# A change to a kernel

A Trainium2 kernel in raw Bass. Each change is traced through the code before it is run; then its result is given, and at the end why.

## The inputs

From the reference program:

~~~python
D_MODEL = 1024
BATCH = 1
SEQ = 256
DEPTH = 2
D_MIX = D_MODEL
D_FF = 2816
NORM_EPS = 1e-6
CONV_W = 4
A_WIDTH = 384
A_HEADS = 6
A_HEAD_DIM = A_WIDTH // A_HEADS
LRU_C = 8.0
B_WIDTH = 384
B_HEADS = 6
B_HEAD_DIM = B_WIDTH // B_HEADS
B_GROUPS = 2
B_STATE = 128
B_CHUNK = 128
B_CONV_DIM = B_WIDTH + 2 * B_GROUPS * B_STATE
B_IN = B_WIDTH + B_CONV_DIM + B_HEADS
C_WIDTH = 256
C_GROUPS = 4
C_GROUP_DIM = C_WIDTH // C_GROUPS
C_CHUNK = 128
IN_COLS = 2 * A_WIDTH + B_IN + 2 * C_WIDTH
DEPTH_2 = 1
SSM_WIDTH = D_MODEL // 2
SSM_GROUP = 16
SSM_GROUPS = SSM_WIDTH // SSM_GROUP
SSM_STATE = 64
DT_MIN = 1e-3
DT_MAX = 1e-1
CONV_CH = D_MODEL // 2
CONV_K = 3
HEAD_DIM = 64
N_HEADS = (D_MODEL // 2) // HEAD_DIM
N_KV_HEADS = 2
GQA = N_HEADS // N_KV_HEADS
ATTN_WIDTH = N_HEADS * HEAD_DIM
KV_WIDTH = N_KV_HEADS * HEAD_DIM
CMP_BLOCK = 32
SEL_BLOCK = 64
N_SELECT = 16
WINDOW = 512
CMP_HIDDEN = 256
Q_CHUNK = 64
FORCE_SCORE = 1e4
NSA_BRANCHES = 3
MIX_BRANCHES = 3
RMS_EPS = 1e-6
def setup_inputs(seed=0):
    out = dict(first_inputs(seed))
    for name, value in second_inputs(seed + 1).items():
        if name != "x":
            out[name + "_2"] = value
    return out
def setup_inputs(seed=0):
    import zlib
    import numpy as np
    out = dict(_drawn_inputs(seed))
    spreads = {}
    factors = {'lru_b_r': 26.412,
     'lru_b_i': 8.0,
     'sgu_ln_g': 3.511,
     'sgu_ln_b': 8.0,
     'mix_norm_g_2': 5.507,
     'ssm_lam_re_2': 200.0,
     'q_norm_g_2': 64.0,
     'k_norm_g_2': 64.0,
     'cmp_pe_2': 49.232,
     'ffn_norm_g_2': 45.578,
     'ssm_lam_im_2': 64.0,
     'ssm_b_re_2': 64.0,
     'ssm_b_im_2': 64.0,
     'ssm_c_re_2': 64.0,
     'ssm_c_im_2': 64.0,
     'ssm_d_2': 4.507,
     'ssm_log_dt_2': 64.0,
     'ssm_w_glu_2': 3.823,
     'cmp_w1_2': 4.454,
     'cmp_w2_2': 4.01}
    for name, (base, spread) in spreads.items():
        noise = np.random.default_rng([zlib.crc32(name.encode()), seed]).standard_normal(out[name].shape)
        drawn = base * np.exp(spread * noise) if base else spread * noise
        out[name] = jnp.asarray(drawn.astype(out[name].dtype))
    for name, factor in factors.items():
        out[name] = (out[name] * factor).astype(out[name].dtype)
    return out
~~~

## The kernel

This version passes the check below. Parts that the changes do not touch are left out, as marked.

~~~python
import concourse.bass as bass
from concourse import mybir
from concourse.alu_op_type import AluOpType as ALU
from contextlib import ExitStack
F32 = mybir.dt.float32
F32R = mybir.dt.float32r
ACT = mybir.ActivationFunctionType
AX = mybir.AxisListType
P = 128
S = 256
T = S // P
D = 1024
KD = D // P
FF = 2816
FT = FF // P
CH = 1024
RING = 6
EPS = 1e-6
NEG = -1e30
LAYERS = 2
# ... lines 21 to 24 left out
HD = 64
# ... lines 26 to 37 left out
C_ZDT, C_XBC, C_REC, C_GATE, C_PAD, C_UV, C_OUT = 0, 4, 11, 14, 17, 18, 22
ZDT = BW + HEADS
# ... lines 40 to 51 stand in the diff
LATE = {}
for _i in range(KD):
# ... lines 54 to 58 left out
TWO_PI = 6.283185
# ... lines 60 to 62 left out
    at, out = 0, {}
# ... lines 64 to 71 left out
PF, NPF = columns(("pre_g", KD), ("post_g", D))
PN, NPN = columns(("cw", 12), ("ssm_d", 4), ("lre", 16), ("lim", 16), ("ldt", 16), ("c", 1024), ("q_g", HD),
# ... lines 74 to 79 left out
    def inc(self, ins):
        ins.then_inc(self.sem, 1)
        self.k += 1
    def wait(self, eng, k):
        eng.wait_ge(self.sem, self.base + k)
# ... lines 85 to 103 left out
BANK = {name: k % 4 for k, name in enumerate(BANKED)}
BY_DVE = ["cs", "xtok0", "xtok1"] + [f"csb{h}" for h in range(HEADS)] + ["sgu0", "sgu1"]
# ... lines 106 to 116 stand in the diff
for _r in range(ROUNDS):
    _turn = [f"pt{_r - 1}"] if _r else []
# ... lines 119 to 143 left out
def block_program(nc, stream, x_in, pf_a, pf_b, pm, pm2, out):
    ctx = ExitStack()
    with ctx:
# ... lines 147 to 154 left out
        xn = sb("xn", [P, T, D])
# ... lines 156 to 161 left out
        pfa = sb("pfa", [P, NPF])
        pfb = sb("pfb", [P, NPF])
        par = sb("par", [P, NPM])
        ident = sb("ident", [P, P])
# ... lines 166 to 229 left out
        frac = m1("frac", [P, 2, S])
        v2, g2 = m1("v2", [P, 2, S]), m1("g2", [P, 2, S])
        rotated = m1("rotated", [P, 2, 2, 2, S])
        y5t = m1("y5t", [P, S])
        tokens_f = m1("tokens_f", [P, S])
        identr, maskr = m1("identr", [P, P], F32R), m1("maskr", [P, P], F32R)
# ... lines 236 to 238 left out
        s5p = m1("s5p", [P, 8, 16])
        qk_ms, qk_rstd = m1("qk_ms", [P, 24]), m1("qk_rstd", [P, 24])
        kc_st = m1("kc_st", [P, 2])
        halves = m1("halves", [P, 24])
        magic = m1("magic", [P, 2])
        nm, rs = m1("nm", [P, 2, 2]), m1("rs", [P, 2, 2, 2, 2])
        uT = u32
        gates32 = [pfb[:, j * S:(j + 1) * S] for j in range(4)] + [xn[:, t, j * S:(j + 1) * S] for t in range(T) for j in range(2)]
        gates32 += [pfa[:, j * S:(j + 1) * S] for j in range(4)]
        xc = v2[:, :, :].rearrange("p w (j n) -> p w j n", j=16)
        hid = g2
        minus_cre = par[:, NPN + 4 * S:NPN + 6 * S]
        sq = sm[:, :, :, :].rearrange("p t b n -> p t (b n)")
        vcs = sm[:, 1, :, :].rearrange("p b (h n) -> p (b h) n", h=4)
# ... lines 253 to 264 left out
        consumed = sem("consumed")
# ... lines 266 to 268 left out
        pfa_loaded, pfb_loaded, par_loaded = sem("pfa_loaded"), sem("pfb_loaded"), sem("par_loaded")
# ... lines 270 to 340 left out
        job2, evac2, vec2 = one("job"), one("evac"), one("vec")
# ... lines 342 to 346 left out
        consts2 = sem("consts2")
        block = ctx.enter_context(nc.Block())
        def chunk(tensor, place, c, n=1):
# ... lines 350 to 354 left out
        def split_hi(act, place, cs):
            for c in cs:
                cols = used(place, c)
                act.wait_ge(arrived[place.slot(c)], place.loaded(c))
                act.wait_ge(consumed, place.count(c))
                nc.scalar.activation(chunk(whi, place, c)[:, cols], chunk(raw, place, c)[:, cols], ACT.Copy).then_inc(hi_ready, 1)
        def split_lo(dve, place, cs):
            for c in cs:
                cols = used(place, c)
                dve.wait_ge(hi_ready, place.count(c))
                nc.vector.tensor_tensor(chunk(wlo, place, c)[:, cols], chunk(raw, place, c)[:, cols], chunk(whi, place, c)[:, cols].bitcast(F32),
                                        ALU.subtract).then_inc(lo_ready, 1)
        def split_lo_pool(pool, place, cs):
            pool.wait_ge(lo_ready, place.count(cs[0] - 1))
            for c in cs:
                cols = used(place, c)
# ... lines 371 to 377 left out
        def bc(ap, n):
            return ap.unsqueeze(2).broadcast_to([P, ap.shape[1], n])
# ... lines 380 to 418 left out
        def low(dve, q, g, granules):
            for i in granules:
                dve.wait_ge(xhi_ready, q * 8 + (i + 1))
                for a in range(2):
                    bank, t, k = granule(i, a)
                    ins = nc.vector.scalar_tensor_tensor(out=xlo[:, k, t * P:(t + 1) * P], in0=bank, scalar=g[:, k:k + 1],
# ... lines 425 to 448 left out
        def update(dve, p, t):
            dve.wait_ge(prstd_ready, p * T + (t + 1))
            dve.wait_ge(upd_ready, p * 2 * T + (2 * t + 2))
            for h in range(2):
                nc.vector.scalar_tensor_tensor(out=x[:, t, halves_of(h)], in0=xn[:, t, halves_of(h)], scalar=prstd[:, t:t + 1],
                                               in1=x[:, t, halves_of(h)], op0=ALU.mult, op1=ALU.add).then_inc(x_ready, 1)
# ... lines 455 to 559 left out
        def ffn_pe(pe, n, q, place, turns):
# ... lines 561 to 588 left out
            def down(at, j, c, hidden):
# ... lines 590 to 592 left out
                for t in range(T):
                    for h in range(2):
                        cols = halves_of(h)
# ... lines 596 to 598 left out
            def first_down(at, c, hidden):
# ... lines 600 to 602 left out
                for t in range(T):
                    for h in range(2):
                        cols = halves_of(h)
# ... lines 606 to 640 left out
        def ffn_act(act, n, q, place, following):
            def head(t):
                act.wait_ge(rstd_ready, q * T + (t + 1))
                nc.scalar.activation(sg[:, t, :].rearrange("p (j n) -> p j n", j=2), pairs(W[t][:, :])[:, :, 0, :], ACT.Silu,
                                     scale=xrstd[:, t:t + 1]).then_inc(sg_ready, 1)
# ... lines 646 to 721 left out
        def bank(name, cols=slice(0, 512)):
# ... lines 723 to 738 left out
        def mix_pe(pe, q, r, place, turns):
# ... lines 740 to 742 left out
            def channels(name, c):
                begin(pe, BANKED, name)
                pe.wait_ge(lo_ready, place.count(c))
                hi, lo = chunk(whi, place, c), chunk(wlo, place, c)
                for k in range(KD):
                    m = product(bank(name, slice(0, S)), hi[:, k * P:(k + 1) * P], lo[:, k * P:(k + 1) * P],
                                xhi[:, k, :], xlo[:, k, :], k == 0, k == KD - 1)
                m[-1].then_inc(consumed, 1)
            def tokens(name, t, c, n, at=0, first=False):
                chunks = -(-KD * n // CH)
# ... lines 753 to 811 left out
            for h in range(HEADS):
                g = h // 3
                m_ready.wait(pe, g + 1)
                w, cols = dm[:, g, h % 3], slice(h * HD, (h + 1) * HD)
# ... lines 816 to 845 left out
            for i, k in enumerate(OUT_ORDER[:-HELD]):
# ... lines 847 to 853 left out
                for t in range(T):
                    for h in range(2):
                        cols = slice(h * 512, (h + 1) * 512)
# ... lines 857 to 862 left out
        def mix_act(act, place):
            def emptied(name, ins):
                evac.inc(ins)
                assert BY_ACT[evac.k - 1] == name, name
            def projected(c):
                act.wait_ge(consumed, place.count(c) + RING)
# ... lines 869 to 956 left out
        def mix_dve(dve, place):
            def step(ins):
                vstep.inc(ins)
                vstep.wait(dve, vstep.k)
            def conv(out_, bank_, w, b, done):
                step(nc.vector.tensor_scalar(out_, bank_, w[:, 3:4], b, ALU.mult, ALU.add))
                for late in range(1, 4):
                    ins = nc.vector.scalar_tensor_tensor(out=out_[:, late:], in0=bank_[:, 0:S - late], scalar=w[:, 3 - late:4 - late], in1=out_[:, late:],
# ... lines 965 to 969 left out
            def projected(c):
                dve.wait_ge(consumed, place.count(c) + RING)
            def emptied(name, ins):
                vec.inc(ins)
                assert BY_DVE[vec.k - 1] == name, name
# ... lines 975 to 1003 left out
            for t in range(T):
                ins = nc.vector.scalar_tensor_tensor(out=ad[:, t, :], in0=sp_[:, t * HEADS:(t + 1) * HEADS], scalar=-1.0, in1=ea[:, :], op0=ALU.mult, op1=ALU.mult)
# ... lines 1006 to 1054 left out
            for t in range(T):
                evac.wait(dve, BY_ACT.index(f"uv{t}") + 1)
# ... lines 1057 to 1080 left out
        def bank2(name, cols=slice(0, 512)):
            return W[BANK2[name]][:, cols] if BANK2[name] < SPARE else acc[:, 1, 512:D][:, cols]
        def begin2(pe, name):
            i = BANKED2.index(name)
            before = [other for other in BANKED2[:i] if BANK2[other] == BANK2[name]][-1:]
            if before:
                before = before[0]
                if before in BY_ACT2:
                    evac2.wait(pe, BY_ACT2.index(before) + 1)
                else:
                    vec2.wait(pe, BY_DVE2.index(before) + 1)
        def nkeys(t):
            return (t + 1) * P
        def mix2_pe(pe, q, r, place, turns):
# ... lines 1095 to 1097 left out
            def channels(name, c):
                begin2(pe, name)
                pe.wait_ge(lo_ready, place.count(c))
                hi, lo = chunk(whi, place, c), chunk(wlo, place, c)
                for k in range(KD):
                    m = product(bank2(name, slice(0, S)), hi[:, k * P:(k + 1) * P], lo[:, k * P:(k + 1) * P],
                                xhi[:, k, :], xlo[:, k, :], k == 0, k == KD - 1)
                m[-1].then_inc(consumed, 1)
            def tokens(name, t, c, n, at=0, first=False):
                chunks = -(-KD * n // CH)
                pe.wait_ge(lo_ready, place.count(c + chunks - 1))
# ... lines 1109 to 1129 left out
            for b in range(3):
                channels(f"u{b}", D_U + b)
            begin2(pe, "kv0")
            done("kv0", tokens("kv0", 0, D_KV, 512)[-1])
# ... lines 1134 to 1160 stand in the diff
                for b in range(2):
                    hidden = hidT[:, b, :] if w == 0 else pcT[:, b, :]
# ... lines 1163 to 1169 stand in the diff
                    name = f"qt{t}{b}"
                    begin2(pe, name)
                    for a in range(4):
# ... lines 1173 to 1189 stand in the diff
                for h in range(8):
                    m = nc.tensor.matmul(bank2(f"cs{t}", slice(h * 8, h * 8 + 8)), qT[:, h, t * P:(t + 1) * P], kcT[:, (h // 4) * 8:(h // 4) * 8 + 8], start=True, stop=True)
# ... lines 1192 to 1195 left out
            def scores(r):
                h, t = r // 2, r % 2
                begin2(pe, f"sc{r}")
                if r == 0:
                    masks.wait(pe, 2)
# ... lines 1201 to 1228 left out
            def turn(r):
                t = r % 2
                begin2(pe, f"pt{r}")
                evac2.wait(pe, BY_ACT2.index(f"sc{r}") + 1)
# ... lines 1233 to 1242 left out
            def compressed_values(t):
                begin2(pe, f"co{t}")
                evac2.wait(pe, BY_ACT2.index("pct") + 1)
                vec2.wait(pe, BY_DVE2.index("cmp1") + 1)
                done(f"co{t}", nc.tensor.matmul(bank2(f"co{t}"), pcT[:, t, :], vcs.rearrange("p h n -> p (h n)"), start=True, stop=True))
            def values(r):
                h, t = r // 2, r % 2
                evac2.wait(pe, BY_ACT2.index(f"pt{r}") + 1)
# ... lines 1251 to 1288 left out
            for i in range(KD):
# ... lines 1290 to 1292 left out
                for name, c, left, right in ((f"lin{i}", LATE[f"lin{i}"], (y5hi, y5lo), (y5hi, y5lo)), (f"br{i}", LATE[f"br{i}"], (cvhi, cvlo), (ohi, olo))):
                    begin2(pe, name)
                    pe.wait_ge(lo_ready, place.count(c))
                    if i == 0:
                        y5_split.wait(pe, 4)
                        cv_split.wait(pe, 4)
                        vec2.wait(pe, BY_DVE2.index("ot3") + 1)
# ... lines 1300 to 1305 left out
            for k in range(KD - HELD):
# ... lines 1307 to 1310 left out
                for t in range(T):
                    for h in range(2):
                        cols = slice(h * 512, (h + 1) * 512)
# ... lines 1314 to 1318 left out
            held(pe, place, [D_OUT + KD - HELD + n for n in range(HELD)],
                 lambda n, t: (mxhi[:, KD - HELD + n, t * P:(t + 1) * P], mxlo[:, KD - HELD + n, t * P:(t + 1) * P]),
                 lambda n: mix_lo.wait(pe, KD - HELD + n + 1), turns)
        def mix2_act(act, place):
            def emptied(name, ins):
                evac2.inc(ins)
                assert BY_ACT2[evac2.k - 1] == name, (name, BY_ACT2[evac2.k - 1])
            def projected(c):
                act.wait_ge(consumed, place.count(c) + RING)
# ... lines 1328 to 1340 stand in the diff
                for i in range(2):
                    tab_k.inc(nc.scalar.activation(frac[:, i, :], tokens_f[:, :], ACT.Identity, scale=s5p[:, 2, 2 * g + i:2 * g + i + 1], bias=magic[:, 0:1]))
                tab_k.wait(act, 4 * g + 2)
                for i in range(2):
                    tab_k.inc(nc.scalar.activation(frac[:, i, :], frac[:, i, :], ACT.Identity, bias=magic[:, 1:2]))
            def tables(g):
                o = table[g % 2]
                if g == 1:
                    wc_ready.wait(act, 1)
                frac_ready.wait(act, g + 1)
                if g >= 2:
                    rot_ready.wait(act, 2 * g - 2)
                tab.inc(nc.scalar.activation(o[:, :, 1, :], frac[:, :, :], ACT.Sin, scale=TWO_PI))
                tab.inc(nc.scalar.activation(o[:, :, 0, :], frac[:, :, :], ACT.Sin, scale=TWO_PI / 2))
                tab.wait(act, 4 * g + 2)
# ... lines 1356 to 1366 stand in the diff
            copy("q1", xn[:, 1, 0:512], bank2("q1"))
            split_hi(act, place, range(6, 10))
            for i in range(4):
                w, h = i // 2, i % 2
                projected(D_KVC + i)
                for p in range(2):
                    rows = slice(p * HD, (p + 1) * HD)
                    src = bank2(f"kvc{i}", slice(0, S))[rows].rearrange("d (b j p) -> d j b p", b=8, p=2)[:, :, :, p]
                    ins = nc.scalar.activation(xc[rows, w, :, h * 8:h * 8 + 8], src, ACT.Copy)
                emptied(f"kvc{i}", ins)
                split_hi(act, place, [10 + i])
# ... lines 1378 to 1392 stand in the diff
            projected(D_U3)
            copy("u3", uT[:, 3, :], bank2("u3", slice(0, S)))
            split_hi(act, place, [22])
# ... lines 1396 to 1412 stand in the diff
                if w == 0:
# ... lines 1414 to 1423 stand in the diff
                    copy(f"qt{t}{b}", qT[:, 4 * b:4 * b + 4, t * P:(t + 1) * P], bank2(f"qt{t}{b}")[0:HD].rearrange("p (a n) -> p a n", a=4))
# ... lines 1425 to 1434 stand in the diff
            early(7)
            def turned_back(p):
# ... lines 1437 to 1448 left out
            for r in range(ROUNDS):
# ... lines 1450 to 1457 left out
                if 3 <= r <= 12 and r % 3 == 0:
                    vec2.wait(act, BY_DVE2.index(f"cv{r - 1}") + 1)
# ... lines 1460 to 1491 left out
            for i in range(KD):
# ... lines 1493 to 1508 left out
                projected(c + 1)
                split_hi(act, place, [c + 7])
# ... lines 1511 to 1520 stand in the diff
                pool_step.wait(pool, pool_step.k)
            c4 = par[:, PN["c"]].rearrange("p (r i n) -> p r i n", r=16, i=2)
# ... lines 1523 to 1530 left out
            step(tt(d3, cim, bc(s5p[:, 1, :], 32), ALU.mult))
            step(tt(cim, b3, d3, ALU.add))
# ... lines 1533 to 1538 stand in the diff
                if r >= 2:
                    job2.wait(pool, JOB2[f"y5{r // 2 * 2 - 1}"])
                tt(rotated[:, r % 2, 1, :, :], g2[:, :, :], sinr, ALU.mult)
                rot_ready.inc(tt(rotated[:, r % 2, 0, :, :], g2[:, :, :], cosr, ALU.mult))
        def mix2_dve(dve, place):
            def step(ins):
                vstep2.inc(ins)
                vstep2.wait(dve, vstep2.k)
            def emptied(name, ins):
                vec2.inc(ins)
                assert BY_DVE2[vec2.k - 1] == name, (name, BY_DVE2[vec2.k - 1])
# ... lines 1550 to 1555 stand in the diff
            s5v.wait(dve, 2)
            step(ts(sp(7), sp(6), 1.0 / TWO_PI_EXACT, MAGIC, ALU.mult, ALU.add))
            step(ts(sp(7), sp(7), MAGIC, None, ALU.subtract))
            for part in TWO_PI_PARTS:
# ... lines 1560 to 1578 stand in the diff
            step(tt(sp(5), sp(5), sp(3), ALU.mult))
            step(ts(sp(5), sp(5), 1.0, None, ALU.subtract))
# ... lines 1581 to 1590 left out
            step(tt(sp(1), sp(5), par[:, PN["lim"]], ALU.mult))
            step(tt(sp(0), sp(0), sp(1), ALU.subtract))
# ... lines 1593 to 1623 stand in the diff
                    ins = tt(kb, kb, par[:, PN["k_g"]][:, (b + 1) * HD:(b + 2) * HD].unsqueeze(1).broadcast_to([P, 2, HD]), ALU.mult)
                    if b == 0:
# ... lines 1626 to 1642 stand in the diff
                m3 = cmask[:, t, 0, :].unsqueeze(1).broadcast_to([P, 8, 8])
                o3 = cmask[:, t, 1, :].unsqueeze(1).broadcast_to([P, 8, 8])
# ... lines 1645 to 1662 left out
            def combine(j):
                job2.wait(dve, JOB2[f"pv{4 * j + 3}"])
                evac2.wait(dve, BY_ACT2.index(f"sc{4 * j + 3}") + 1)
                scale = rs[:, j % 2, :, :, :]
# ... lines 1667 to 1674 left out
                if j == 0:
# ... lines 1676 to 1682 stand in the diff
                job2.wait(dve, JOB2[f"sc{r}"])
                if r >= 2:
                    evac2.wait(dve, BY_ACT2.index(f"sc{r - 2}") + 1)
# ... lines 1686 to 1696 left out
            for r in range(ROUNDS):
                vec2.wait(dve, BY_DVE2.index(f"bu{r}") + 1)
# ... lines 1699 to 1712 left out
                if r < 12:
                    j = r // 3
                    if r % 3 == 1:
                        dve.wait_ge(consumed, place.count(D_CONV[r]) + RING)
                        evac2.wait(dve, BY_ACT2.index(f"cv{r - 1}") + 1)
# ... lines 1718 to 1746 left out
            for i in range(KD):
# ... lines 1748 to 1753 left out
                if late:
                    evac2.wait(dve, BY_ACT2.index(f"g{i}2") + 1)
# ... lines 1756 to 1796 left out
        def _(pool):
            nc.gpsimd.memset(ident[:, :], 0.0).then_inc(pads, 1)
# ... lines 1799 to 1802 left out
            nc.gpsimd.affine_select(out=ident[:, :], in_=ident[:, :], compare_op=ALU.not_equal, fill=1.0, base=0, pattern=[[-1, P]], channel_multiplier=1).then_inc(consts, 1)
# ... lines 1804 to 1806 left out
            nc.gpsimd.memset(small[:, 1:2], EPS).then_inc(consts, 1)
# ... lines 1808 to 1835 left out
            nc.gpsimd.memset(y5t[:, 0:P], 0.0).then_inc(pads, 1)
# ... lines 1837 to 1839 left out
            nc.gpsimd.memset(halves[:, :], -0.5).then_inc(pads, 1)
            nc.gpsimd.memset(magic[:, 0:1], MAGIC).then_inc(pads, 1)
            nc.gpsimd.memset(magic[:, 1:2], -MAGIC).then_inc(pads, 1)
            nc.gpsimd.memset(zpad[:, 0:2], 0.0).then_inc(consts2, 1)
            nc.gpsimd.memset(pc[:, :, :, :], 0.0).then_inc(consts2, 1)
            pool.wait_ge(pads, 12)
            nc.gpsimd.tensor_copy(tokens_f[:, :], ints).then_inc(consts2, 1)
            nc.gpsimd.affine_select(out=y5t[:, 0:P], in_=y5t[:, 0:P], compare_op=ALU.is_ge, fill=NEG, base=0, pattern=[[-1, P]], channel_multiplier=1).then_inc(consts2, 1)
            nc.gpsimd.affine_select(out=mask8[:, :], in_=mask8[:, :], compare_op=ALU.is_ge, fill=0.0, base=0, pattern=[[-16, 8]], channel_multiplier=1).then_inc(pads, 1)
            pool.wait_ge(pads, 13)
            nc.gpsimd.affine_select(out=mask8[:, :], in_=mask8[:, :], compare_op=ALU.is_ge, fill=0.0, base=15, pattern=[[16, 8]], channel_multiplier=-1).then_inc(consts2, 1)
            for i, fill in enumerate((NEG, 0.0)):
                nc.gpsimd.affine_select(out=cmask[:, :, i, :], in_=cmask[:, :, i, :], compare_op=ALU.is_ge, fill=fill, base=-31, pattern=[[P, T], [-32, 8]], channel_multiplier=1).then_inc(consts2, 1)
            nc.gpsimd.memset(cst[:, :], 0.0).then_inc(consts2, 1)
# ... lines 1854 to 1857 left out
        def _(act):
# ... lines 1859 to 1864 left out
            act.dma_start(pfa[:, :], pf_a[0]).then_inc(pfa_loaded, 16)
# ... lines 1866 to 1868 left out
            for l in range(LAYERS):
# ... lines 1870 to 1872 left out
                act.dma_start(par[:, :], pm[l]).then_inc(par_loaded, 16)
                act.dma_start(pfb[:, :], pf_b[l]).then_inc(pfb_loaded, 16)
                ffn_act(act, l * 2, l * 3, f1, mx)
                act.wait_ge(par_loaded, (l + 1) * 16)
                mix_enter_act(act, l * 3, l * 3 + 1, par[:, PM["pre_g"]], mx, f1.count(FFN_CHUNKS - 1), 0.5)
                act.dma_start(pfa[:, :], pf_a[l + 1]).then_inc(pfa_loaded, 16)
                mix_act(act, mx)
# ... lines 1880 to 1893 stand in the diff
        @block.vector
        def _(dve):
# ... lines 1896 to 1904 left out
            for l in range(LAYERS):
# ... lines 1906 to 1909 left out
                dve.wait_ge(par_loaded, (l + 1) * 16)
# ... lines 1911 to 1920 left out
                if l == 0:
# ... lines 1922 to 1929 stand in the diff
            split_lo(dve, last_place, [2, 3])
# ... lines 1931 to 1961 left out
def region(w):
    import numpy as np
    k, n = w.shape
    flat = w.reshape(k // P, P, n).transpose(1, 0, 2).reshape(P, -1)
    chunks = -(-flat.shape[1] // CH)
    flat = np.concatenate([flat, np.zeros((P, chunks * CH - flat.shape[1]), w.dtype)], axis=1)
    return flat.reshape(P, chunks, CH).transpose(1, 0, 2)
# ... lines 1969 to 1979 left out
    return (list(region(np.concatenate([z, dt], axis=1))) + [channel_chunks(xbc)[b] for b in XBC_ORDER] + list(channel_chunks(rec))
            + list(channel_chunks(gate)) + [np.zeros((P, CH), w_in.dtype)] + list(region(uv)) + [rows[k] for k in OUT_ORDER])
# ... lines 1982 to 1995 left out
def mix_params(a, l):
    import numpy as np
    parts = [per_partition(a["mix_pre_g"][l]), taps(a["lru_conv_w"][l]), per_partition(a["lru_conv_b"][l]),
# ... lines 1999 to 2003 left out
    return np.concatenate(parts, axis=1)
def mix2_chunks(a):
# ... lines 2006 to 2008 left out
    u, c_b, c_c, c_x, q, kc, vc, ks, vs, kw, vw, ng, mg = np.split(w, cut, axis=1)
# ... lines 2010 to 2017 left out
    chunks = {}
    conv = [v for k in range(4) for v in (c_c[k], c_x[k], c_b[k])]
# ... lines 2020 to 2028 stand in the diff
    for i in range(KD):
        parts += [mg[b * KD + i] for b in range(3) if (i, b) not in EARLY]
# ... lines 2031 to 2035 left out
def mix2_params(a):
# ... lines 2037 to 2045 left out
    parts = [taps(a["conv_w_2"][0]), per_partition(a["ssm_d_2"][0]), states(a["ssm_lam_re_2"][0]),
             states(a["ssm_lam_im_2"][0]), states(np.repeat(a["ssm_log_dt_2"][0], HD)), c.reshape(P, -1), across(a["q_norm_g_2"][0]),
             across(a["k_norm_g_2"][0].reshape(-1)), pe, w2, per_partition(a["ffn_norm_g_2"][0])]
    return np.concatenate(parts, axis=1)
def kernel(**inputs):
# ... lines 2051 to 2054 left out
    parts = []
# ... lines 2056 to 2078 left out
~~~

## The check

Each version is built for the chip and then run in the instruction-level simulator with its race detector on. The run must end, and the outputs must be finite and agree with the reference within bounds. A version can fail by a data race, a semaphore race, a deadlock, NaN or inf, wrong values, a read of memory that it has not written, or a refusal by the build. The simulator fills memory that was never written with NaN and refuses most reads of bytes that still belong to an earlier tile.

## Change 1, to the kernel above

~~~diff
--- before.py
+++ after.py
@@ -40,12 +40,13 @@
 BY_POOL = range(8, C_UV)
 XBC_ORDER = [3, 4, 5, 6, 0, 1, 2]
 OUT_ORDER = [0, 1, 2, 3, 4, 5, 6, 7]
-D_Q, D_KVC, D_NG, D_U, D_KV, D_U3, D_W1, D_EARLY = 0, 4, 8, 9, 12, 16, 17, 25
+D_Q, D_KVC, D_NG, D_U, D_KV, D_U3, D_MIXED = 0, 4, 8, 9, 12, 16, 17
+W1_CHUNK = [D_MIXED + c for c in (0, 1, 3, 4, 6, 7, 9, 10)]
 EARLY = [(i, b) for i in range(KD) for b in range(3)][:17]
-D_ROUNDS = D_EARLY + 8
+D_ROUNDS = D_MIXED + 16
 D_CONV = [D_ROUNDS + c for c in (0, 1, 2, 4, 5, 6, 7, 9, 10, 11, 12, 14)]
 D_B = [D_ROUNDS + c for c in (3, 8, 13, 18)]
-E_CHUNK = [D_EARLY + j for j in range(8)] + [D_ROUNDS + c for c in (15, 16, 17, 19, 20, 21, 22, 23, 24)]
+E_CHUNK = [D_MIXED + c for c in (2, 5, 8, 11, 12, 13, 14, 15)] + [D_ROUNDS + c for c in (15, 16, 17, 19, 20, 21, 22, 23, 24)]
 SPLIT_AFTER = {0: [6], 1: [7], 2: [8], 3: [9, 10], 4: [11], 5: [12], 6: [13], 7: [14, 15], 8: [16], 9: [17],
                10: [18], 11: [19, 20], 12: [21], 13: [22], 14: [23], 15: [24, 25]}
 SPLIT_AFTER = {r: [D_ROUNDS + c for c in cs] for r, cs in SPLIT_AFTER.items()}
@@ -106,11 +107,12 @@
 BY_ACT = [name for name in BANKED[:BANKED.index("sgu0")] if name not in BY_DVE and name[:3] not in ("rec", "xbc")]
 Y_ORDER = ["ya", "ybt0", "ybt1", "ybt2", "yct0", "yct1"]
 ROUNDS = 16
-BANKED2 = (["q0", "q1"] + [f"kvc{i}" for i in range(4)] + ["ng", "u0", "u1", "u2", "kv0", "kv1", "u3", "hid0", "hid1", "e0", "e1",
-           "hidt0", "hidt1", "e2", "cmp0", "cmp1", "e3", "qt00", "qt01", "qt10", "qt11", "kt0", "kt1", "e4", "kct", "e5", "e6", "cs0", "cs1", "e7"])
+BANKED2 = (["q0", "q1"] + [f"kvc{i}" for i in range(4)] + ["ng", "u0", "u1", "u2", "kv0", "kv1", "u3", "hid0", "e0", "e1", "hid1", "e2",
+           "e3", "hidt0", "hidt1", "e4", "cmp0", "cmp1", "e5", "qt00", "qt01", "qt10", "qt11", "kt0", "kt1", "kct", "e6", "cs0", "cs1", "e7"])
 BANK2 = {name: k % 4 for k, name in enumerate(BANKED2)}
 BY_DVE2 = ["cmp1", "cs0", "cs1", "bu0"]
-BY_ACT2 = [name for name in BANKED2 if name not in BY_DVE2]
+BY_ACT2 = BANKED2[:BANKED2.index("hid0")] + ["e0", "hid0", "e1", "e2", "hid1"]
+BY_ACT2 += [name for name in BANKED2[BANKED2.index("e3"):] if name not in BY_DVE2]
 JOBS2 = ["q0", "kv0"] + [name for name in BANKED2[BANKED2.index("hidt0"):] if name[0] != "e"]
 SCORES, INPUTS, TURNED, CHANNEL = [(len(BANKED2) + k) % 4 for k in range(4)]
 SPARE = 4
@@ -1134,27 +1136,31 @@
             begin2(pe, "kv1")
             release(tokens("kv1", 1, D_KV, 512), 4)
             channels("u3", D_U3)
-            for w in range(2):
-                begin2(pe, f"hid{w}")
-                xc_ready.wait(pe, w + 1)
-                for j in range(16):
-                    c = D_W1 + 4 * w + j // 4
+            def early(*js):
+                for j in js:
+                    channels(f"e{j}", E_CHUNK[j])
+            def compress(w, half):
+                if half == 0:
+                    begin2(pe, f"hid{w}")
+                    xc_ready.wait(pe, w + 1)
+                for j in range(8 * half, 8 * half + 8):
+                    c = W1_CHUNK[4 * w + j // 4]
                     pe.wait_ge(lo_ready, place.count(c))
                     at = slice(j % 4 * S, (j % 4 + 1) * S)
                     m = product(bank2(f"hid{w}", slice(0, S))[0:16], xchi[:, w, j, :], xclo[:, w, j, :], chunk(whi, place, c)[:, at], chunk(wlo, place, c)[:, at], j == 0, j == 15)[-1]
                     if j % 4 == 3:
                         m.then_inc(consumed, 1)
-            def early(*js):
-                for j in js:
-                    channels(f"e{j}", E_CHUNK[j])
-            early(0, 1)
+            for w in range(2):
+                for half in range(2):
+                    compress(w, half)
+                    early(2 * w + half)
             for w in range(2):
                 begin2(pe, f"hidt{w}")
                 evac2.wait(pe, BY_ACT2.index(f"hid{w}") + 1)
                 for b in range(2):
                     m = nc.tensor.transpose(bank2(f"hidt{w}", slice(b * 16, b * 16 + 16)), hid[0:16, w, b * P:(b + 1) * P], ident[0:16, 0:16])
                 done(f"hidt{w}", m)
-            early(2)
+            early(4)
             for w in range(2):
                 begin2(pe, f"cmp{w}")
                 evac2.wait(pe, BY_ACT2.index(f"hidt{w}") + 1)
@@ -1163,7 +1169,7 @@
                     m = nc.tensor.matmul(bank2(f"cmp{w}", slice(0, HD))[0:16 if w == 0 else P], hidden, par[:, PN["w2"]][:, (2 * w + b) * HD:(2 * w + b + 1) * HD],
                                          start=b == 0, stop=b == 1)
                 done(f"cmp{w}", m)
-            early(3)
+            early(5)
             qn_ready.wait(pe, T)
             for t in range(T):
                 for b in range(2):
@@ -1173,17 +1179,17 @@
                         h = 4 * b + a
                         m = nc.tensor.transpose(bank2(name, slice(a * P, (a + 1) * P))[0:HD], xn[:, t, h * HD:(h + 1) * HD], ident[:, :])
                     done(name, m)
+            qn_ready.wait(pe, 2 * T)
             for t in range(T):
                 name = f"kt{t}"
                 begin2(pe, name)
                 for a in range(4):
                     m = nc.tensor.transpose(bank2(name, slice(a * P, (a + 1) * P))[0:HD], xn[:, t, 512 + a * HD:512 + (a + 1) * HD], ident[:, :])
                 done(name, m)
-            early(4)
             begin2(pe, "kct")
             kcn_ready.wait(pe, 1)
             done("kct", nc.tensor.transpose(bank2("kct", slice(0, 16))[0:HD], kcn[0:16, :], ident[0:16, 0:16]))
-            early(5, 6)
+            early(6)
             evac2.wait(pe, BY_ACT2.index("kct") + 1)
             for t in range(T):
                 begin2(pe, f"cs{t}")
@@ -1328,13 +1334,6 @@
             def copy(name, o, i):
                 emptied(name, nc.scalar.activation(o, i, ACT.Copy))
             split_hi(act, place, [4, 5])
-            act.wait_ge(par_loaded, 3 * 16)
-            s5a.inc(nc.scalar.activation(s5p[:, 0, :], par[:, PN["ldt"]], ACT.Exp))
-            s5v.wait(act, 2)
-            s5a.inc(nc.scalar.activation(s5p[:, 3, :], s5p[:, 1, :], ACT.Exp))
-            s5v.wait(act, 3)
-            s5a.inc(nc.scalar.activation(s5p[:, 4, :], s5p[:, 2, :], ACT.Sin, scale=TWO_PI))
-            s5a.inc(nc.scalar.activation(s5p[:, 5, :], s5p[:, 2, :], ACT.Sin, scale=TWO_PI / 2))
             def turns(g):
                 if g:
                     tab.wait(act, 4 * g - 2)
@@ -1356,11 +1355,6 @@
                 tab.inc(nc.scalar.activation(o[:, :, 0, :], o[:, :, 0, :], ACT.Square))
                 tab.wait(act, 4 * g + 3)
                 tab.inc(nc.scalar.activation(o[:, :, 0, :], o[:, :, 0, :], ACT.Identity, scale=-2.0, bias=1.0))
-            masks.inc(nc.scalar.activation(identr[:, :], ident[:, :], ACT.Copy))
-            masks.inc(nc.scalar.activation(maskr[:, :], y5t[:, 0:P], ACT.Copy))
-            turns(0)
-            tables(0)
-            turns(1)
             job2.wait(act, JOB2["q0"])
             copy("q0", xn[:, 0, 0:512], bank2("q0"))
             projected(D_Q + 3)
@@ -1378,15 +1372,31 @@
             projected(D_NG)
             emptied("ng", nc.scalar.activation(ngate[:, :], bank2("ng", slice(0, 48)), ACT.Sigmoid))
             split_hi(act, place, [14])
-            for b in range(3):
+            def inputs(b):
                 projected(D_U + b)
                 copy(f"u{b}", uT[:, b, :], bank2(f"u{b}", slice(0, S)))
                 split_hi(act, place, [15 + b])
+            act.wait_ge(par_loaded, 3 * 16)
+            s5a.inc(nc.scalar.activation(s5p[:, 0, :], par[:, PN["ldt"]], ACT.Exp))
+            s5v.wait(act, 2)
+            s5a.inc(nc.scalar.activation(s5p[:, 3, :], s5p[:, 1, :], ACT.Exp))
+            inputs(0)
+            s5v.wait(act, 3)
+            s5a.inc(nc.scalar.activation(s5p[:, 4, :], s5p[:, 2, :], ACT.Sin, scale=TWO_PI))
+            s5a.inc(nc.scalar.activation(s5p[:, 5, :], s5p[:, 2, :], ACT.Sin, scale=TWO_PI / 2))
+            inputs(1)
+            act.wait_ge(consts2, 8)
+            turns(0)
+            inputs(2)
             for w in range(2):
                 xc32.wait(act, w + 1)
                 xcs.inc(nc.scalar.activation(xchi[:, w], xc[:, w], ACT.Copy))
+            masks.inc(nc.scalar.activation(identr[:, :], ident[:, :], ACT.Copy))
+            masks.inc(nc.scalar.activation(maskr[:, :], y5t[:, 0:P], ACT.Copy))
+            tables(0)
             job2.wait(act, JOB2["kv0"])
             copy("kv0", xn[:, 0, 512:], bank2("kv0"))
+            turns(1)
             projected(D_KV + 3)
             copy("kv1", xn[:, 1, 512:], bank2("kv1"))
             split_hi(act, place, range(18, 22))
@@ -1396,17 +1406,19 @@
             evac2.wait(act, evac2.k)
             for b in range(4):
                 ucopy.inc(nc.scalar.activation(y5hi[:, b, :], uT[:, b, :], ACT.Copy))
-            for w in range(2):
-                projected(D_W1 + 4 * w + 3)
-                emptied(f"hid{w}", nc.scalar.activation(hid[0:16, w, :], bank2(f"hid{w}", slice(0, S))[0:16], ACT.Gelu_apprx_tanh))
-                split_hi(act, place, range(D_W1 + 6 + 4 * w, D_W1 + 10 + 4 * w))
             def early(*js):
                 for j in js:
                     projected(E_CHUNK[j])
                     copy(f"e{j}", gates32[j], bank2(f"e{j}", slice(0, S)))
                     if not 8 <= j < 12:
                         split_hi(act, place, [E_CHUNK[j] + 6])
-            early(0, 1)
+            for w in range(2):
+                split_hi(act, place, [c + 6 for c in W1_CHUNK[4 * w:4 * w + 2]])
+                early(2 * w)
+                projected(W1_CHUNK[4 * w + 3])
+                emptied(f"hid{w}", nc.scalar.activation(hid[0:16, w, :], bank2(f"hid{w}", slice(0, S))[0:16], ACT.Gelu_apprx_tanh))
+                split_hi(act, place, [c + 6 for c in W1_CHUNK[4 * w + 2:4 * w + 4]])
+                early(2 * w + 1)
             for w in range(2):
                 job2.wait(act, JOB2[f"hidt{w}"])
                 src = bank2(f"hidt{w}", slice(0, 32)).rearrange("p (b n) -> p b n", b=2)
@@ -1414,10 +1426,10 @@
                     copy("hidt0", hidT[:, :, :], src)
                 else:
                     copy("hidt1", pcT[:, :, :].rearrange("p b (h n) -> p b h n", h=8), src.unsqueeze(2).broadcast_to([P, 2, 8, 16]))
-            early(2)
+            early(4)
             job2.wait(act, JOB2["cmp0"])
             copy("cmp0", kcn[0:16, :], bank2("cmp0", slice(0, HD))[0:16])
-            early(3)
+            early(5)
             for t in range(T):
                 for b in range(2):
                     job2.wait(act, JOB2[f"qt{t}{b}"])
@@ -1425,10 +1437,9 @@
             for t in range(T):
                 job2.wait(act, JOB2[f"kt{t}"])
                 copy(f"kt{t}", kT[:, :, t * P:(t + 1) * P], bank2(f"kt{t}")[0:HD].rearrange("p (a n) -> p a n", a=4))
-            early(4)
             job2.wait(act, JOB2["kct"])
             copy("kct", kcT[:, :], bank2("kct", slice(0, 16))[0:HD])
-            early(5, 6)
+            early(6)
             for t in range(T):
                 csm.wait(act, t + 1)
                 cexp.inc(nc.scalar.activation(ce[:, t], ce[:, t], ACT.Exp))
@@ -1511,10 +1522,11 @@
             mixed_high(KD - 1)
             split_hi(act, place, range(D_PAD + 6, MIX2_CHUNKS + 2))
         def mix2_pool(pool):
+            def mean_pow(out_, in_, n):
+                nrm.inc(nc.gpsimd.tensor_tensor(out_, in_, halves[:, 0:T * n].rearrange("p (t n) -> p t n", t=T), ALU.pow))
+            means, rstds = [v[:, :].rearrange("p (t n) -> p t n", t=T) for v in (qk_ms, qk_rstd)]
             s5m.wait(pool, 1)
-            nrm.inc(nc.gpsimd.tensor_tensor(qk_rstd[:, :], qk_ms[:, :], halves[:, 0:24], ALU.pow))
-            s5m.wait(pool, 2)
-            nrm.inc(nc.gpsimd.tensor_tensor(kc_st[0:16, 1:2], kc_st[0:16, 0:1], halves[0:16, 0:1], ALU.pow))
+            mean_pow(rstds[:, :, 0:8], means[:, :, 0:8], 8)
             coef_ready.wait(pool, 1)
             def step(ins):
                 pool_step.inc(ins)
@@ -1533,6 +1545,10 @@
             step(tt(d3, a3, small[:, 0:1].unsqueeze(2).broadcast_to([P, 16, 32]), ALU.mult))
             step(tt(d3, d3, d3, ALU.add))
             wc_ready.inc(nc.gpsimd.tensor_copy(cre, a3))
+            s5m.wait(pool, 2)
+            mean_pow(rstds[:, :, 8:12], means[:, :, 8:12], 4)
+            s5m.wait(pool, 3)
+            nrm.inc(nc.gpsimd.tensor_tensor(kc_st[0:16, 1:2], kc_st[0:16, 0:1], halves[0:16, 0:1], ALU.pow))
             for r in range(ROUNDS):
                 cosr, sinr = [table[r // 2 % 2][:, r % 2, i, :].unsqueeze(1).broadcast_to([P, 2, S]) for i in range(2)]
                 scanned.wait(pool, 2 * r + 2)
@@ -1550,6 +1566,26 @@
             tt, ts, stt = nc.vector.tensor_tensor, nc.vector.tensor_scalar, nc.vector.scalar_tensor_tensor
             sp = lambda i: s5p[:, i, :]
             split_lo(dve, place, [4, 5])
+            split_lo(dve, place, range(6, 10))
+            def fraction(g):
+                for i in range(2):
+                    tab_k.wait(dve, 4 * g + 4)
+                    step(stt(out=frac[:, i, :], in0=tokens_f[:, :], scalar=s5p[:, 2, 2 * g + i:2 * g + i + 1], in1=frac[:, i, :], op0=ALU.mult, op1=ALU.subtract))
+                frac_ready.inc(ts(frac[:, :, :], frac[:, :, :], 0.5, -0.5, ALU.min, ALU.max))
+            means = qk_ms[:, :].rearrange("p (t n) -> p t n", t=T)
+            def squared(t, cols, heads, at):
+                n = cols.stop - cols.start
+                step(tt(sq[:, t, 0:n], xn[:, t, cols], xn[:, t, cols], ALU.mult))
+                step(nc.vector.tensor_reduce(qk_ms[:, t * 12 + at:t * 12 + at + heads], sq[:, t, 0:n].rearrange("p (h n) -> p h n", h=heads), AX.X, ALU.add))
+            def mean(cols):
+                s5m.inc(ts(means[:, :, cols], means[:, :, cols], 1.0 / HD, EPS, ALU.mult, ALU.add))
+            for t in range(T):
+                evac2.wait(dve, BY_ACT2.index(f"q{t}") + 1)
+                squared(t, slice(0, 512), 8, 0)
+            mean(slice(0, 8))
+            split_lo(dve, place, range(10, 14))
+            split_lo(dve, place, [14])
+            dve.wait_ge(par_loaded, (LAYERS + 1) * 16)
             s5a.wait(dve, 1)
             s5v.inc(tt(sp(6), par[:, PN["lim"]], sp(0), ALU.mult))
             s5v.inc(tt(sp(1), par[:, PN["lre"]], sp(0), ALU.mult))
@@ -1560,19 +1596,13 @@
                 step(stt(out=sp(6), in0=sp(7), scalar=-part, in1=sp(6), op0=ALU.mult, op1=ALU.add))
             step(ts(sp(2), sp(6), 1.0 / TWO_PI_EXACT, 0.5, ALU.mult, ALU.min))
             s5v.inc(ts(sp(2), sp(2), -0.5, None, ALU.max))
-            def fraction(g):
-                for i in range(2):
-                    tab_k.wait(dve, 4 * g + 4)
-                    step(stt(out=frac[:, i, :], in0=tokens_f[:, :], scalar=s5p[:, 2, 2 * g + i:2 * g + i + 1], in1=frac[:, i, :], op0=ALU.mult, op1=ALU.subtract))
-                frac_ready.inc(ts(frac[:, :, :], frac[:, :, :], 0.5, -0.5, ALU.min, ALU.max))
-            s5v.wait(dve, 3)
-            fraction(0)
-            fraction(1)
-            split_lo(dve, place, range(6, 10))
-            for t in range(T):
-                evac2.wait(dve, BY_ACT2.index(f"q{t}") + 1)
-                step(tt(sq[:, t, :], xn[:, t, 0:512], xn[:, t, 0:512], ALU.mult))
-                step(nc.vector.tensor_reduce(qk_ms[:, t * 12:t * 12 + 8], sq[:, t, :].rearrange("p (h n) -> p h n", h=8), AX.X, ALU.add))
+            split_lo(dve, place, [15])
+            nrm.wait(dve, 1)
+            for t in range(T):
+                q3 = xn[:, t, 0:512].rearrange("p (h n) -> p h n", h=8)
+                step(tt(q3, q3, bc(qk_rstd[:, t * 12:t * 12 + 8], HD), ALU.mult))
+                qn_ready.inc(stt(out=q3, in0=q3, scalar=HD ** -0.5, in1=par[:, PN["q_g"]].unsqueeze(1).broadcast_to([P, 8, HD]), op0=ALU.mult, op1=ALU.mult))
+            split_lo(dve, place, [16])
             s5a.wait(dve, 4)
             step(tt(sp(5), sp(5), sp(5), ALU.mult))
             step(ts(sp(5), sp(5), -2.0, 1.0, ALU.mult, ALU.add))
@@ -1593,31 +1623,30 @@
             step(tt(sp(0), sp(0), sp(6), ALU.mult))
             step(ts(sp(5), sp(0), -1.0, None, ALU.mult))
             coef_ready.inc(ts(sp(1), sp(7), -1.0, None, ALU.mult))
-            split_lo(dve, place, range(10, 14))
-            split_lo(dve, place, [14])
-            split_lo(dve, place, range(15, 18))
             for w in range(2):
                 evac2.wait(dve, BY_ACT2.index(f"kvc{2 * w + 1}") + 1)
                 xc32.inc(tt(xc[:, w], xc[:, w], bc(par[:, PN["pe"]][:, w * 16:(w + 1) * 16], 16), ALU.add))
+            dve.wait_ge(consts2, 8)
+            fraction(0)
+            split_lo(dve, place, [17])
             for w in range(2):
                 xcs.wait(dve, w + 1)
                 xc_ready.inc(tt(xclo[:, w], xc[:, w], xchi[:, w].bitcast(F32), ALU.subtract))
-            for t in range(T):
-                evac2.wait(dve, BY_ACT2.index(f"kv{t}") + 1)
-                step(tt(sq[:, t, 0:S], xn[:, t, 512:768], xn[:, t, 512:768], ALU.mult))
-                step(nc.vector.tensor_reduce(qk_ms[:, t * 12 + 8:t * 12 + 12], sq[:, t, 0:S].rearrange("p (h n) -> p h n", h=4), AX.X, ALU.add))
-            s5m.inc(ts(qk_ms[:, :], qk_ms[:, :], 1.0 / HD, EPS, ALU.mult, ALU.add))
+            evac2.wait(dve, BY_ACT2.index("kv0") + 1)
+            squared(0, slice(512, 768), 4, 8)
+            fraction(1)
+            evac2.wait(dve, BY_ACT2.index("kv1") + 1)
+            squared(1, slice(512, 768), 4, 8)
+            mean(slice(8, 12))
             split_lo(dve, place, range(18, 22))
             split_lo(dve, place, [22])
             for b in range(4):
                 ucopy.wait(dve, b + 1)
                 uhl_ready.inc(tt(y5lo[:, b, :], uT[:, b, :], y5hi[:, b, :].bitcast(F32), ALU.subtract))
-            nrm.wait(dve, 1)
-            for t in range(T):
-                q3 = xn[:, t, 0:512].rearrange("p (h n) -> p h n", h=8)
+            split_lo(dve, place, range(23, 26))
+            nrm.wait(dve, 2)
+            for t in range(T):
                 k3 = xn[:, t, 512:768].rearrange("p (h n) -> p h n", h=4)
-                step(tt(q3, q3, bc(qk_rstd[:, t * 12:t * 12 + 8], HD), ALU.mult))
-                step(stt(out=q3, in0=q3, scalar=HD ** -0.5, in1=par[:, PN["q_g"]].unsqueeze(1).broadcast_to([P, 8, HD]), op0=ALU.mult, op1=ALU.mult))
                 step(tt(k3, k3, bc(qk_rstd[:, t * 12 + 8:t * 12 + 12], HD), ALU.mult))
                 for b in range(2):
                     kb = k3[:, 2 * b:2 * b + 2, :]
@@ -1626,17 +1655,17 @@
                         step(ins)
                     else:
                         qn_ready.inc(ins)
-            split_lo(dve, place, range(D_W1 + 6, D_EARLY + 6))
-            split_lo(dve, place, range(D_EARLY + 6, D_EARLY + 8))
+            split_lo(dve, place, range(26, 29))
+            split_lo(dve, place, range(29, E_CHUNK[4] + 7))
             evac2.wait(dve, BY_ACT2.index("cmp0") + 1)
             step(tt(sq[0:16, 0, 0:HD], kcn[0:16, :], kcn[0:16, :], ALU.mult))
             step(nc.vector.tensor_reduce(kc_st[0:16, 0:1], sq[0:16, 0, 0:HD], AX.X, ALU.add))
             s5m.inc(ts(kc_st[0:16, 0:1], kc_st[0:16, 0:1], 1.0 / HD, EPS, ALU.mult, ALU.add))
-            nrm.wait(dve, 2)
+            nrm.wait(dve, 3)
             job2.wait(dve, JOB2["cmp1"])
             emptied("cmp1", tt(vcs, bank2("cmp1", slice(0, HD)).unsqueeze(1).broadcast_to([P, 8, HD]), bc(mask8[:, :], HD), ALU.mult))
             kcn_ready.inc(stt(out=kcn[0:16, :], in0=kcn[0:16, :], scalar=kc_st[0:16, 1:2], in1=par[0:16, PN["k_g"]][:, 0:HD], op0=ALU.mult, op1=ALU.mult))
-            split_lo(dve, place, range(D_EARLY + 8, D_EARLY + 13))
+            split_lo(dve, place, range(E_CHUNK[5] + 6, E_CHUNK[6] + 7))
             for t in range(T):
                 job2.wait(dve, JOB2[f"cs{t}"])
                 c3 = ce[:, t]
@@ -1676,7 +1705,7 @@
                     evac2.wait(dve, BY_ACT2.index("co1") + 1)
                 combined.inc(tt(o, o, four[:, :, :, 0, :], ALU.add))
                 combined.wait(dve, j + 1)
-            split_lo(dve, place, [D_EARLY + 13])
+            split_lo(dve, place, [E_CHUNK[7] + 6])
             def front(r):
                 h, t = r // 2, r % 2
                 nk = nkeys(t)
@@ -1880,14 +1909,14 @@
                 act.wait_ge(pfb_loaded, (l + 1) * 16)
                 ffn_enter_act(act, l * 3 + 1, l * 3 + 2, weights_b, f2, mx.count(MIX_CHUNKS - 1), 1)
                 following = layer_places(1)[0] if l == 0 else mix2_place
+                if l == LAYERS - 1:
+                    act.dma_start(par[:, 0:NPN], pm2).then_inc(par_loaded, 16)
                 ffn_act(act, l * 2 + 1, l * 3 + 2, f2, following)
                 act.wait_ge(pfa_loaded, (l + 2) * 16)
                 if l == 0:
                     ffn_enter_act(act, l * 3 + 2, l * 3 + 3, weights_a, following, f2.count(FFN_CHUNKS - 1), 0.5)
                 else:
                     mix_enter_act(act, l * 3 + 2, l * 3 + 3, weights_a, following, f2.count(FFN_CHUNKS - 1), 0.5)
-            act.dma_start(par[:, 0:NPN], pm2).then_inc(par_loaded, 16)
-            act.wait_ge(consts2, 8)
             mix2_act(act, mix2_place)
             ffn_enter_act(act, None, 7, par[:, PN["ffn_g"]], last_place, None, None)
             ffn_act(act, 4, 7, last_place, None)
@@ -1922,8 +1951,6 @@
                     ffn_enter_dve(dve, l * 3 + 2, l * 3 + 3, pfb[:, PF["post_g"]], weights_a, following, f2.count(FFN_CHUNKS - 1), held_eps)
                 else:
                     mix_enter_dve(dve, l * 3 + 2, l * 3 + 3, LAYERS, pfb[:, PF["post_g"]], weights_a, following, f2.count(FFN_CHUNKS - 1), held_eps)
-            dve.wait_ge(par_loaded, (LAYERS + 1) * 16)
-            dve.wait_ge(consts2, 8)
             mix2_dve(dve, mix2_place)
             g = par[:, PN["ffn_g"]]
             plain_update(dve, 6, 0, FFN3_BASE)
@@ -2020,9 +2047,9 @@
     chunks.update(zip(D_CONV, conv))
     chunks.update(zip(D_B, b))
     parts = list(region(q)) + twice + list(region(ng)) + [u[0], u[1], u[2]] + list(region(np.concatenate([ks, kw, vs, vw], axis=1))) + [u[3]]
-    parts += [c for i in range(2) for c in region(a["cmp_w1_2"][0, i])]
+    chunks.update(zip(W1_CHUNK, [c for i in range(2) for c in region(a["cmp_w1_2"][0, i])]))
     chunks.update(zip(E_CHUNK, [mg[b * KD + i] for i, b in EARLY]))
-    parts += [chunks[c] for c in range(D_EARLY, D_ROUNDS + 25)]
+    parts += [chunks[c] for c in range(D_MIXED, D_ROUNDS + 25)]
     def half(v, i):
         return v[:, i * P:(i + 1) * P].reshape(4, P, P).transpose(1, 0, 2).reshape(P, -1)
     glu, conv_out, w_o = a["ssm_w_glu_2"][0], a["conv_w_out_2"][0], a["nsa_w_o_2"][0]
~~~

### Trace

1. Hunks in order.
   - Constants: `W1_CHUNK` = 17,18,20,21,23,24,26,27; the first eight of `E_CHUNK` = 19,22,25,28,29,30,31,32; `D_ROUNDS` = 17+16 = 33 (formerly 25+8 = 33).
   - `BANKED2`, `BY_ACT2`: new order of PSUM banks and of ACT evacuations.
   - `mix2_pe`: hid halves interleaved with e0..e3; e4 moves before cmp, e5 before qt; a second `qn_ready` wait before kt.
   - `mix2_act`: s5a, turns, tables and masks moved among the u, xc and kv copies; early copies reordered.
   - `mix2_pool`: the pow is split into q, k and kc parts (`s5m` 1,2,3; `nrm` 1,2,3).
   - `mix2_dve`: q norm moved early, k norm later, fractions and `split_lo` ranges moved.
   - Callers: `par` DMA issued before the last layer's `ffn_act`; `par_loaded` and `consts2` waits moved inside.
   - Host: `chunks` filled by `W1_CHUNK`, joined from `D_MIXED`.

2. Does PE consume chunks in stream order? `compress(0,0)` takes 17,18; e0 19; `compress(0,1)` 20,21; e1 22; `compress(1,0)` 23,24; e2 25; `compress(1,1)` 26,27; e3 28; then e4 29, e5 30, e6 31, e7 32. That is monotone, and the host fills the same indices.

3. ACT splits: `range(18, 22)` and 22 come first. w=0 gives 23,24, e0 gives 25, then 26,27, then e1 28; w=1 gives 29,30, e2 31, 32,33, e3 34; e4 35, e5 36, e6 37, e7 38. DVE splits 23–25, 26–28, 29–35 (`E_CHUNK[4] + 7` = 36 exclusive), 36–37 (30+6 to 31+7 exclusive), then `E_CHUNK[7] + 6` = 38. The two lists agree.

4. ACT evacuation order against `BY_ACT2`: the code runs `early(0)`, hid0, `early(1)`, `early(2)`, hid1, `early(3)`. The list has e0,hid0,e1,e2,hid1, then e3,hidt0,hidt1,e4,cmp0,e5,qt.., kt.., kct,e6. These match, so the assert in `emptied` holds here.

5. Can the hid interleave deadlock? Positions: hid0 13 (bank 1), e0 14 (2), e1 15 (3), hid1 16 (0), e2 17 (1), e3 18 (2). e2 needs hid0 evacuated; ACT does that after e0 and chunk 21, which PE has already consumed. e3 needs e0. hid1 needs u3. No cycle appears.

6. Counts on the split norm. DVE `mean(slice(0, 8))` makes `s5m` 1, Pool makes `nrm` 1, and DVE `nrm.wait(dve, 1)` follows. Pool then needs `coef_ready`, which DVE increments before its `nrm.wait(dve, 2)`. `s5m` 2 comes from `mean(slice(8, 12))`, and 3 from kc. `qn_ready` gets T=2 from q and 2 more from k at b==1; PE waits T before qt and 2*T before kt. These agree.

7. DVE, ACT and fractions: `fraction(0)` needs `tab_k` 4 from `turns(0)`, which ACT reaches after `inputs(1)`; that needs u1, whose chunk 10 was split earlier. `tables(0)` needs `frac_ready` 1. `turns(1)` waits `tab` 2, so `frac` has been read by both Sin steps before it is overwritten. `fraction(1)` follows kv0, and ACT issues `turns(1)` after kv0. This chain is free of a cycle.

8. Where do the moved early copies land? `copy(f"e{j}", gates32[j], ...)`. The printed list is `gates32 = [pfb[...] for j in range(4)] + [xn[:, t, j * S:(j + 1) * S] for t in range(T) for j in range(2)]`, then pfa. So e0..e3 go to `pfb`, e4 to `xn[:, 0, 0:256]`, e5 to `xn[:, 0, 256:512]`, e6 to `xn[:, 1, 0:256]`, e7 to `xn[:, 1, 256:512]`. The diff does not touch this list.

9. What lives in those bytes? `copy("q0", xn[:, 0, 0:512], bank2("q0"))`; DVE normalises them in place through `q3`, and PE reads them in `nc.tensor.transpose(..., xn[:, t, h * HD:(h + 1) * HD], ident[:, :])` for h = 4b+a. Thus qt00 reads `xn[:, 0, 0:256]` and qt01 reads `xn[:, 0, 256:512]`. Formerly e4 followed qt and kt on both PE and ACT, and ACT had waited `JOB2[f"qt{t}{b}"]` before its copy. Now `early(4)` and `early(5)` stand before the qt copies.

10. e4 against qt00. qt00 is position 25, bank 1; the last earlier user of bank 1 is e4 at 21. `begin2` therefore waits for `evac2` to reach e4, so the e4 write is complete before qt00 reads. The read gets gate projections in place of q heads 0..3 of tile 0: ordered, finite and wrong.

11. e5 against qt01. qt01 is position 26, bank 2; the last user is cmp0 at 22, so PE waits only for cmp0's evacuation. ACT after cmp0 does `projected(E_CHUNK[5])`, a wait on `consumed`, which the last e5 matmul raises, and then writes `xn[:, 0, 256:512]`. PE goes on from that matmul to qt00 and then qt01, whose four transposes read the same bytes. qt00's waits are e4 and `qn_ready` T; neither is after e5's copy. ACT waits for no qt job before that copy. Is there another edge? The first wait on PE that covers e5 is qt11 (position 28, bank 0, previous user e5 at 24), after qt01. So an ACT write and a PE read of the same SBUF bytes are unordered. The engines run in parallel with only semaphores between them, as the Trainium skill's big-picture page says, so this is a data race.

12. e6 and e7: e6 is copied after `kct`, hence after all qt jobs, and e7 comes later still; both target tile 1 of `xn` safely.

13. The early `par` DMA: ACT issues it after `ffn_enter_act` of the second layer's f2. The reads of layer 1's `par` lie in the mix and, for `post_g`, in DVE's part of that entry; the exact waits are left out. New readers wait at 48: ACT before s5a, DVE before its `sp(6)` product. PE's `w2` read comes through hidt evacuated by ACT after that wait.

14. Weighing: chunk order, evacuation order and counts hold. The fault is the early copies of e4 and e5 into the q storage. The e5/qt01 pair has no ordering on any schedule, so the race detector should report it during the run; the wrong q heads from e4 would show only when outputs are compared. The forecast is a data race first, with wrong values behind it.

Verdict before the run: it fails with a data race (chance of passing: 3 in 100).

### Result

The version failed with a data race.

~~~text
RaceCondition: Single-core race (core 0)
WRITE(xn) without proper synchronization with prior op READ(xn) which is PE instruction #5675, but this WRITE is only synchronized with PE instructions through #5670.
Prior Instruction I-11141 :  PE Matmult wait:S[n_evac]>=23 out=[dt.float32@work2_set:[[512, 64], [1, 128]]] in=[dt.float32@ident_set:[[128, 128], [1, 128]], dt.float32@xn_set+256:[[2048, 128], [1, 64]]] start_tensor_calc=True stop_tensor_calc=True is_transpose=True tile_size=(128, 64) tile_position=(0, 0) 
Current Instruction I-1970 : ACT Activation wait:S[consumed]>=361 out=[dt.float32@xn_set+256:[[2048, 128], [1, 256]]] in=[dt.float32@work0_set:[[512, 128], [1, 256]], 0, 1, 0] func=ActivationFunctionType.Copy  update:S[n_evac]++1
~~~

## Trying a fix

Step 11 found this race: ACT's e5 copy from bank 0 writes `xn+256`, which qt01's transpose in bank 2 reads; that read's `n_evac` 23 is cmp0. Step 10's e4 overwrite is the same slip. Both copies must follow the qt reads, with banks and splits reordered.

~~~diff
--- before.py
+++ after.py
@@ -109,5 +109,5 @@
 ROUNDS = 16
 BANKED2 = (["q0", "q1"] + [f"kvc{i}" for i in range(4)] + ["ng", "u0", "u1", "u2", "kv0", "kv1", "u3", "hid0", "e0", "e1", "hid1", "e2",
-           "e3", "hidt0", "hidt1", "e4", "cmp0", "cmp1", "e5", "qt00", "qt01", "qt10", "qt11", "kt0", "kt1", "kct", "e6", "cs0", "cs1", "e7"])
+           "e3", "hidt0", "hidt1", "cmp0", "cmp1", "qt00", "qt01", "qt10", "qt11", "e4", "e5", "kt0", "kt1", "kct", "e6", "cs0", "cs1", "e7"])
 BANK2 = {name: k % 4 for k, name in enumerate(BANKED2)}
 BY_DVE2 = ["cmp1", "cs0", "cs1", "bu0"]
@@ -1161,5 +1161,4 @@
                     m = nc.tensor.transpose(bank2(f"hidt{w}", slice(b * 16, b * 16 + 16)), hid[0:16, w, b * P:(b + 1) * P], ident[0:16, 0:16])
                 done(f"hidt{w}", m)
-            early(4)
             for w in range(2):
                 begin2(pe, f"cmp{w}")
@@ -1170,5 +1169,4 @@
                                          start=b == 0, stop=b == 1)
                 done(f"cmp{w}", m)
-            early(5)
             qn_ready.wait(pe, T)
             for t in range(T):
@@ -1180,4 +1178,5 @@
                         m = nc.tensor.transpose(bank2(name, slice(a * P, (a + 1) * P))[0:HD], xn[:, t, h * HD:(h + 1) * HD], ident[:, :])
                     done(name, m)
+            early(4, 5)
             qn_ready.wait(pe, 2 * T)
             for t in range(T):
@@ -1427,12 +1426,11 @@
                 else:
                     copy("hidt1", pcT[:, :, :].rearrange("p b (h n) -> p b h n", h=8), src.unsqueeze(2).broadcast_to([P, 2, 8, 16]))
-            early(4)
             job2.wait(act, JOB2["cmp0"])
             copy("cmp0", kcn[0:16, :], bank2("cmp0", slice(0, HD))[0:16])
-            early(5)
             for t in range(T):
                 for b in range(2):
                     job2.wait(act, JOB2[f"qt{t}{b}"])
                     copy(f"qt{t}{b}", qT[:, 4 * b:4 * b + 4, t * P:(t + 1) * P], bank2(f"qt{t}{b}")[0:HD].rearrange("p (a n) -> p a n", a=4))
+            early(4, 5)
             for t in range(T):
                 job2.wait(act, JOB2[f"kt{t}"])
@@ -1657,5 +1655,5 @@
                         qn_ready.inc(ins)
             split_lo(dve, place, range(26, 29))
-            split_lo(dve, place, range(29, E_CHUNK[4] + 7))
+            split_lo(dve, place, range(29, E_CHUNK[4] + 6))
             evac2.wait(dve, BY_ACT2.index("cmp0") + 1)
             step(tt(sq[0:16, 0, 0:HD], kcn[0:16, :], kcn[0:16, :], ALU.mult))
@@ -1666,5 +1664,5 @@
             emptied("cmp1", tt(vcs, bank2("cmp1", slice(0, HD)).unsqueeze(1).broadcast_to([P, 8, HD]), bc(mask8[:, :], HD), ALU.mult))
             kcn_ready.inc(stt(out=kcn[0:16, :], in0=kcn[0:16, :], scalar=kc_st[0:16, 1:2], in1=par[0:16, PN["k_g"]][:, 0:HD], op0=ALU.mult, op1=ALU.mult))
-            split_lo(dve, place, range(E_CHUNK[5] + 6, E_CHUNK[6] + 7))
+            split_lo(dve, place, range(E_CHUNK[4] + 6, E_CHUNK[6] + 7))
             for t in range(T):
                 job2.wait(dve, JOB2[f"cs{t}"])
~~~

ACT now waits for every qt job before e4 and e5 overwrite `xn`, closing both overwrites. The new bank order makes qt11 wait for cmp1, so chunk 35's DVE split must follow cmp1's evacuation; otherwise DVE, ACT and PE would wait in a circle. Positions from kt0 onward and the chunk order stay the same. The main remaining risk is a later fault hidden by the first, possibly in left-out readers of `par` or moved buffers. Chance of passing: 82 in 100.

The patched version passed the check.

The pass confirms that nothing that the patch leaves of the change stops it under this check; the patched version was not run on a chip. The patch cures the fault: ACT copies e4 and e5 only after every qt job. It gives up e4 as filler between hidt and cmp and e5 between cmp and qt, and places both before kt. The two moves and the `split_lo` ranges were not tested singly.

## Why change 1 failed

A copy may overwrite storage only when it is ordered, by a wait or through a chain of waits, after every read by another engine that still needs the old bytes. The rule comes from the code's own waits and from the Trainium skill's big-picture page, by which parallel engines synchronize only through semaphores. In the earlier passing kernel e4 and e5 stood after qt and kt, behind ACT's `job2` waits. A chip would be harmed too: e5 may overwrite q before it is read, and e4 surely replaces q heads 0..3 of tile 0 before qt00.

The trace in hindsight. The forecast of a data race was right, and step 11 decided it; the message confirms that pair. Step 13 leaned on left-out lines for the last reads of layer 1's `par` and said so; the patched version keeps that early DMA and passed, which settles it for the simulator only. The second fault, e4 over q heads 0..3 in steps 9 and 10, was not run to a comparison. The patched version lacks it, since e4 still lands in `xn[:, 0, 0:256]` but only after the qt transposes.

To carry over. When a change moves evacuations earlier among other work, look up the destination of each moved copy and check that every read that still needs the old bytes is ordered before the copy, directly or through a chain of waits, not merely that banks and counts agree.
